# HGRN2 intra-chunk score matmuls: how each 64-by-64 diagonal block is issued in stage1

A Trainium2 kernel in Tile, reviewed for correctness before it was run.

## The reference

~~~python
import math
import jax, jax.numpy as jnp
from jax import lax
import numpy as np
D_MODEL = 2048
BATCH = 1
SEQ = 256
DEPTH = 2
N_MIXERS = 2
N_ATTN = (DEPTH + 1) // 2
N_HGRN = DEPTH // 2
ATTN_HEAD_DIM = 64
ATTN_HEADS = D_MODEL // ATTN_HEAD_DIM
ATTN_KV_HEADS = ATTN_HEADS // 8
ATTN_GROUP = ATTN_HEADS // ATTN_KV_HEADS
WINDOW = 128
BLOCK = 128
ATTN_Q_DIM = ATTN_HEADS * ATTN_HEAD_DIM
ATTN_KV_DIM = ATTN_KV_HEADS * ATTN_HEAD_DIM
ATTN_IN_DIM = ATTN_Q_DIM + 2 * ATTN_KV_DIM
ATTN_SCALE = 1.0 / math.sqrt(ATTN_HEAD_DIM)
HGRN_EXPAND = 128
HGRN_HEADS = D_MODEL // HGRN_EXPAND
HGRN_DK = HGRN_EXPAND
HGRN_DV = D_MODEL // HGRN_HEADS
HGRN_FDIM = HGRN_HEADS * HGRN_DK
HGRN_IDIM = HGRN_HEADS * HGRN_DV
HGRN_IN_DIM = 2 * HGRN_FDIM + 2 * HGRN_IDIM
HGRN_SCALE = 1.0 / math.sqrt(HGRN_DK)
CHUNK = 64
D_FF = 4 * D_MODEL
N_MOD = 6
EPS = 1e-6
kernel_name = "hybrid_swa_hgrn2_block"
def rms_norm(x, gain):
    xf = x.astype(jnp.float32)
    y = xf * lax.rsqrt(jnp.mean(xf * xf, axis=-1, keepdims=True) + EPS)
    return (y * gain.astype(jnp.float32)).astype(x.dtype)
def modulate(h, shift, scale):
    return h * (1.0 + scale[:, None, :]) + shift[:, None, :]
def alibi_slopes(n_heads):
    return jnp.exp2(-8.0 * jnp.arange(1, n_heads + 1, dtype=jnp.float32) / n_heads)
def swa_sink_attention(h, w_in, w_out, q_gain, k_gain, sinks):
    B, T, _ = h.shape
    nb = T // BLOCK
    proj = h @ w_in
    q, k, v = jnp.split(proj, [ATTN_Q_DIM, ATTN_Q_DIM + ATTN_KV_DIM], axis=-1)
    q = rms_norm(q.reshape(B, T, ATTN_HEADS, ATTN_HEAD_DIM), q_gain)
    k = rms_norm(k.reshape(B, T, ATTN_KV_HEADS, ATTN_HEAD_DIM), k_gain)
    v = v.reshape(B, T, ATTN_KV_HEADS, ATTN_HEAD_DIM)
    q = q.reshape(B, nb, BLOCK, ATTN_KV_HEADS, ATTN_GROUP, ATTN_HEAD_DIM)
    def band(a):
        ap = jnp.pad(a, ((0, 0), (BLOCK, 0), (0, 0), (0, 0)))
        ap = ap.reshape(B, nb + 1, BLOCK, ATTN_KV_HEADS, ATTN_HEAD_DIM)
        return jnp.concatenate([ap[:, :-1], ap[:, 1:]], axis=2)
    kb, vb = band(k), band(v)
    logits = jnp.einsum('bnqkgd,bnskd->bnkgqs', q, kb,
                        preferred_element_type=jnp.float32) * ATTN_SCALE
    kpos = jnp.arange(2 * BLOCK)
    dist = (jnp.arange(BLOCK) + BLOCK)[:, None] - kpos[None, :]
    in_band = (dist >= 0) & (dist < WINDOW)
    s_abs = (jnp.arange(nb) * BLOCK - BLOCK)[:, None, None] + kpos[None, None, :]
    valid = in_band[None] & (s_abs >= 0)
    slopes = alibi_slopes(ATTN_HEADS).reshape(ATTN_KV_HEADS, ATTN_GROUP)
    alibi = -slopes[:, :, None, None] * jnp.abs(dist).astype(jnp.float32)
    logits = jnp.where(valid[None, :, None, None], logits + alibi, -jnp.inf)
    sink = jnp.broadcast_to(
        sinks.astype(jnp.float32).reshape(1, 1, ATTN_KV_HEADS, ATTN_GROUP, 1, 1),
        logits.shape[:-1] + (1,))
    probs = jax.nn.softmax(jnp.concatenate([logits, sink], axis=-1), axis=-1)[..., :-1]
    out = jnp.einsum('bnkgqs,bnskd->bnqkgd', probs.astype(vb.dtype), vb)
    return out.reshape(B, T, ATTN_Q_DIM) @ w_out
def hgrn2_mixer(h, w_in, w_out, o_gain, lower_bound):
    B, T, _ = h.shape
    nc = T // CHUNK
    proj = (h @ w_in).astype(jnp.float32)
    q, f, v, g = jnp.split(proj, [HGRN_FDIM, 2 * HGRN_FDIM, 2 * HGRN_FDIM + HGRN_IDIM], axis=-1)
    q = jax.nn.silu(q) * HGRN_SCALE
    forget = lower_bound + (1.0 - lower_bound) * jax.nn.sigmoid(f)
    k = 1.0 - forget
    logf = jnp.log(forget)
    def to_chunks(a, d):
        return a.reshape(B, nc, CHUNK, HGRN_HEADS, d)
    q, k, logf = to_chunks(q, HGRN_DK), to_chunks(k, HGRN_DK), to_chunks(logf, HGRN_DK)
    v = to_chunks(v, HGRN_DV)
    b = jnp.cumsum(logf, axis=2)
    piv = b[:, :, CHUNK // 2 - 1:CHUNK // 2]
    causal = jnp.tril(jnp.ones((CHUNK, CHUNK), dtype=bool))
    a = jnp.einsum('bnchd,bnshd->bnhcs', q * jnp.exp(b - piv), k * jnp.exp(piv - b))
    a = jnp.where(causal, a, 0.0)
    o_intra = jnp.einsum('bnhcs,bnshv->bnchv', a, v)
    b_last = b[:, :, -1]
    upd = jnp.einsum('bnshd,bnshv->nbhdv', k * jnp.exp(b_last[:, :, None] - b), v)
    decay = jnp.exp(b_last).transpose(1, 0, 2, 3)
    def step(state, inp):
        dec, u = inp
        return dec[..., None] * state + u, state
    s0 = jnp.zeros((B, HGRN_HEADS, HGRN_DK, HGRN_DV), jnp.float32)
    _, s_before = lax.scan(step, s0, (decay, upd))
    o_inter = jnp.einsum('bnchd,nbhdv->bnchv', q * jnp.exp(b), s_before)
    o = (o_intra + o_inter).reshape(B, T, HGRN_HEADS, HGRN_DV)
    o = rms_norm(o, o_gain) * jax.nn.silu(g).reshape(B, T, HGRN_HEADS, HGRN_DV)
    return o.reshape(B, T, HGRN_IDIM).astype(h.dtype) @ w_out
def squared_relu_mlp(h, w1, w2):
    a = jax.nn.relu(h @ w1)
    return (a * a) @ w2
def setup_inputs(seed: int = 0) -> dict:
    key = jax.random.key(seed)
    ks = jax.random.split(key, 17)
    nrm = jax.random.normal
    f32 = jnp.float32
    x = nrm(ks[0], (BATCH, SEQ, D_MODEL), f32)
    c = nrm(ks[1], (BATCH, D_MODEL), f32)
    mod_w = nrm(ks[2], (DEPTH, D_MODEL, N_MOD * D_MODEL), f32) * (0.5 * D_MODEL ** -0.5)
    mod_b = nrm(ks[3], (DEPTH, N_MOD * D_MODEL), f32) * 0.02
    norm_mix = 1.0 + 0.05 * nrm(ks[4], (DEPTH, D_MODEL), f32)
    norm_mlp = 1.0 + 0.05 * nrm(ks[5], (DEPTH, D_MODEL), f32)
    attn_w_in = nrm(ks[6], (N_ATTN, D_MODEL, ATTN_IN_DIM), f32) * D_MODEL ** -0.5
    attn_w_out = nrm(ks[7], (N_ATTN, ATTN_Q_DIM, D_MODEL), f32) * ATTN_Q_DIM ** -0.5
    attn_q_gain = 1.0 + 0.05 * nrm(ks[8], (N_ATTN, ATTN_HEAD_DIM), f32)
    attn_k_gain = 1.0 + 0.05 * nrm(ks[9], (N_ATTN, ATTN_HEAD_DIM), f32)
    attn_sinks = nrm(ks[10], (N_ATTN, ATTN_HEADS), f32)
    hgrn_w_in = nrm(ks[11], (N_HGRN, D_MODEL, HGRN_IN_DIM), f32) * D_MODEL ** -0.5
    hgrn_w_out = nrm(ks[12], (N_HGRN, HGRN_IDIM, D_MODEL), f32) * HGRN_IDIM ** -0.5
    hgrn_o_gain = 1.0 + 0.05 * nrm(ks[13], (N_HGRN, HGRN_HEADS, HGRN_DV), f32)
    hgrn_lb_logits = 0.5 * nrm(ks[14], (DEPTH, HGRN_FDIM), f32)
    mlp_w1 = nrm(ks[15], (DEPTH, D_MODEL, D_FF), f32) * D_MODEL ** -0.5
    mlp_w2 = nrm(ks[16], (DEPTH, D_FF, D_MODEL), f32) * D_FF ** -0.5
    return {"x": x, "c": c, "mod_w": mod_w, "mod_b": mod_b,
            "norm_mix": norm_mix, "norm_mlp": norm_mlp,
            "attn_w_in": attn_w_in, "attn_w_out": attn_w_out,
            "attn_q_gain": attn_q_gain, "attn_k_gain": attn_k_gain, "attn_sinks": attn_sinks,
            "hgrn_w_in": hgrn_w_in, "hgrn_w_out": hgrn_w_out, "hgrn_o_gain": hgrn_o_gain,
            "hgrn_lb_logits": hgrn_lb_logits, "mlp_w1": mlp_w1, "mlp_w2": mlp_w2}
def reference(x, c, mod_w, mod_b, norm_mix, norm_mlp, attn_w_in, attn_w_out,
              attn_q_gain, attn_k_gain, attn_sinks, hgrn_w_in, hgrn_w_out, hgrn_o_gain,
              hgrn_lb_logits, mlp_w1, mlp_w2):
    lb_p = jax.nn.softmax(hgrn_lb_logits.astype(jnp.float32), axis=0)
    lower_bounds = jnp.cumsum(lb_p, axis=0) - lb_p[0]
    cond = jax.nn.silu(c)
    for i in range(DEPTH):
        mod = cond @ mod_w[i] + mod_b[i]
        sh1, sc1, g1, sh2, sc2, g2 = jnp.split(mod, N_MOD, axis=-1)
        h = modulate(rms_norm(x, norm_mix[i]), sh1, sc1)
        j = i // N_MIXERS
        if i % N_MIXERS == 0:
            y = swa_sink_attention(h, attn_w_in[j], attn_w_out[j], attn_q_gain[j],
                                   attn_k_gain[j], attn_sinks[j])
        else:
            y = hgrn2_mixer(h, hgrn_w_in[j], hgrn_w_out[j], hgrn_o_gain[j], lower_bounds[i])
        x = x + g1[:, None, :] * y
        h = modulate(rms_norm(x, norm_mlp[i]), sh2, sc2)
        x = x + g2[:, None, :] * squared_relu_mlp(h, mlp_w1[i], mlp_w2[i])
    return x
_first_inputs = setup_inputs
def setup_inputs(seed=0):
    import zlib
    import numpy as np
    out = dict(_first_inputs(seed))
    spreads = {}
    factors = {}
    for name, (base, spread) in spreads.items():
        noise = np.random.default_rng([zlib.crc32(name.encode()), seed]).standard_normal(out[name].shape)
        drawn = base * np.exp(spread * noise) if base else spread * noise
        out[name] = __import__('jax').numpy.asarray(drawn.astype(out[name].dtype))
    for name, factor in factors.items():
        out[name] = (out[name] * factor).astype(out[name].dtype)
    return out
_narrow_inputs = setup_inputs
def setup_inputs(seed=0):
    out = dict(_narrow_inputs(seed))
    wider = {'norm_mix': 4.44,
     'attn_q_gain': 12.0,
     'attn_k_gain': 12.0,
     'hgrn_o_gain': 6.59,
     'hgrn_lb_logits': 7.19}
    for name, times in wider.items():
        mean = out[name].mean()
        out[name] = (mean + times * (out[name] - mean)).astype(out[name].dtype)
    return out
_drawn_inputs = setup_inputs
def setup_inputs(seed=0):
    import zlib
    import numpy as np
    out = dict(_drawn_inputs(seed))
    spreads = {}
    factors = {}
    for name, (base, spread) in spreads.items():
        noise = np.random.default_rng([zlib.crc32(name.encode()), seed]).standard_normal(out[name].shape)
        drawn = base * np.exp(spread * noise) if base else spread * noise
        out[name] = __import__('jax').numpy.asarray(drawn.astype(out[name].dtype))
    for name, factor in factors.items():
        out[name] = (out[name] * factor).astype(out[name].dtype)
    return out
~~~

## The kernel before

This version passed the check below.

Parts that the change does not touch are left out, as marked.

~~~python
from contextlib import ExitStack
import concourse.bass as bass
import concourse.tile as tile
from concourse import mybir
from concourse._compat import with_exitstack
F32 = mybir.dt.float32
F32R = mybir.dt.float32r
I32 = mybir.dt.int32
BF16 = mybir.dt.bfloat16
AF = mybir.ActivationFunctionType
ALU = mybir.AluOpType
AX = mybir.AxisListType
P = 128
T = 256
D = 2048
KB = 16
F = 8192
NCHUNK = F // D
EPS = 1e-6
HEADS = 32
HD = 64
NQ = 16
HG = 16
NRAW = 5
LAG = 2
DT = 3
DV = 1
UN = 3
NB = 3
NW = 5
NCST = 553
LEAD = 2
GPS = 2
EE = 2
SE = 4
GD = 2
class Queue:
    def __init__(self, tc, engine, last, pin):
        self.tc, self.engine, self.last, self.pin = tc, engine, last, pin
    def __getattr__(self, name):
        fn = getattr(self.engine, name)
        def call(*args, **kw):
            r = fn(*args, **kw)
            if self.pin and self.last[:1]:
                self.tc.add_manual_dep(
# ... lines 46 to 52 left out
def trunk(ctx, tc, a, out):
# ... lines 54 to 56 left out
    last = []
    pe, pep = Queue(tc, nc.tensor, last, False), Queue(tc, nc.tensor, last, True)
    const = ctx.enter_context(tc.tile_pool(name="const", bufs=1))
    wpool = ctx.enter_context(tc.tile_pool(name="wpool", bufs=NW))
    xpool = ctx.enter_context(tc.tile_pool(name="xpool", bufs=1))
    tmp = ctx.enter_context(tc.tile_pool(name="tmp", bufs=2))
    psum = ctx.enter_context(tc.tile_pool(name="psum", bufs=1, space=bass.MemoryType.PSUM))
    cst = const.tile([P, NCST], F32, tag="cst", name="cst")
    sp.dma_start(out=cst, in_=a["cst"])
    cond = const.tile([P, D], F32, tag="cond", name="cond")
    xt = [xpool.tile([P, 4, T], F32, tag=f"x{k}", name=f"x{k}") for k in range(4)]
    X = [xt[k // 4][:, k % 4, :] for k in range(KB)]
# ... lines 69 to 82 left out
    ones = const.tile([P, P], F32, tag="ones", name="ones")
    dve.memset(ones, 1.0)
    epsc = const.tile([P, 1], F32, tag="epsc", name="epsc")
    dve.memset(epsc, EPS)
    mods = const.tile([P, 2, 96], F32, tag="mods", name="mods")
    cth = const.tile([P, KB], F32, tag="cth", name="cth")
# ... lines 89 to 91 left out
    for i in range(4):
        cd = tmp.tile([P, 4, P], F32, tag="w", name="cd", bufs=3)
# ... lines 94 to 96 left out
        cb = psum.tile([P, 2 * T], F32, tag="mm", name="cb", bufs=5)
        pe.matmul(cb, lhsT=ones, rhs=cd, start=True, stop=True)
        act.copy(out=cond[:, i * 2 * T:(i + 1) * 2 * T], in_=cb)
    lb = const.tile([P, HG], F32, tag="lb", name="lb")
    om = const.tile([P, HG], F32, tag="om", name="om")
# ... lines 102 to 143 left out
    KH = KB // 2
# ... lines 145 to 156 left out
    NO = len(order)
# ... lines 158 to 180 left out
    W = {}
    ready = set()
    def load_to(p):
        while st["load"] <= p and st["load"] < len(seq):
            e = seq[st["load"]]
            r = wpool.tile([P, D], F32, tag="raw", name="raw", bufs=NRAW)
# ... lines 187 to 195 left out
    def prep_one():
# ... lines 197 to 213 left out
        else:
            W[e[1]] = []
            for i in range(2):
                part = r[:, i * (D // 2):(i + 1) * (D // 2)]
                wh = wpool.tile([P, D // 2], F32R, tag="wh", name="wh")
                wl = wpool.tile([P, D // 2], F32R, tag="wl", name="wl")
# ... lines 220 to 226 left out
    def gemv(l, col, q, r):
# ... lines 228 to 233 left out
        if q == 3:
            row = wt(2 * T)
            act.copy(out=row, in_=gv)
            def fin():
                tp = psum.tile([P, 4, P], F32, tag="sp", name="gt", bufs=2)
                for j in range(4):
                    pep.transpose(tp[:, j, :], row[:, j * P:(j + 1) * P], ident)
                dve.tensor_reduce(out=mods[:, l, col:col + 4],
                                  in_=tp.rearrange("p j (g c) -> p j g c", c=32)[:, :, :, 0],
# ... lines 243 to 253 left out
    class Feed:
# ... lines 255 to 264 left out
        def need(self, upto):
            while self.k < upto:
# ... lines 267 to 270 left out
                self.poll(upto)
    def ahead(extra, must=True):
        w = min(st["w"] + extra, len(wpos) - 1)
        while st["prep"] <= wpos[w]:
# ... lines 275 to 291 left out
    def mmtile():
        return psum.tile([P, 2 * T], F32, tag="mm", name="mm", bufs=5)
# ... lines 294 to 323 left out
    def mm_u(op, evac):
# ... lines 325 to 332 left out
        sc = tmp.tile([P, 1], F32, tag="swc", name="swc", bufs=4)
# ... lines 334 to 412 left out
    def wt(cols=T, name="w"):
        return tmp.tile([P, cols], F32, tag="w", name=name, bufs=3)
# ... lines 415 to 422 left out
    def norm_first():
        ss = psum.tile([P, T], F32, tag="pv", name="ss", bufs=1)
# ... lines 425 to 429 left out
        nstate["ss"] = tmp.tile([P, T], F32, tag="rbs", name="ssum", bufs=1)
        act.copy(out=nstate["ss"], in_=ss)
        return norm_finish(quad)
    def norm_add(kb):
        if kb == 0:
            nstate["ss"] = tmp.tile([P, T], F32, tag="rbs", name="ssum", bufs=1)
# ... lines 436 to 440 left out
    def norm_rstd(sumcol=ones[:, :1]):
        ss = psum.tile([P, 2], F32, tag="sp", name="sst", bufs=2)
        for b in range(2):
            pe.matmul(ss[:, b:b + 1], lhsT=nstate["ss"][:, b * P:(b + 1) * P], rhs=sumcol,
                      start=True, stop=True)
        sm = tmp.tile([P, 8], F32, tag="nsm", name="nsm")
        dve.tensor_scalar(out=sm[:, 0:2], in0=ss, scalar1=1.0 / D, scalar2=EPS,
                          op0=ALU.mult, op1=ALU.add)
        rsqrt(sm[:, 0:2], sm[:, 2:4], sm[:, 4:6], sm[:, 6:8])
        dg = tmp.tile([P, T], F32, tag="dg", name="dg", bufs=1)
# ... lines 451 to 454 left out
    def norm_bcast():
        rb = psum.tile([P, T], F32, tag="sp", name="rb", bufs=2)
        pe.matmul(rb, lhsT=ones, rhs=nstate["dg"], start=True, stop=True)
        rbs = tmp.tile([P, T], F32, tag="rbs", name="rbs", bufs=1)
        act.copy(out=rbs, in_=rb)
# ... lines 460 to 463 left out
    gsc = const.tile([P, 4, KB], F32, tag="gsc", name="gsc")
# ... lines 465 to 476 left out
    def make_h(l, half, rbs, kb, s):
        sh = SH1 if half == 0 else SH2
        g = l * 2 + half
        t = tmp.tile([P, T], F32, tag="ht", name="ht", bufs=2)
# ... lines 481 to 489 left out
    def optile(s, kb, dt=F32R):
        return xpool.tile([P, 2 * T + 2], dt, tag=f"{s}{kb}", name=f"{s}{kb}")
# ... lines 492 to 499 left out
    def start_u(l, half, n=KB):
        sh = SH1 if half == 0 else SH2
        c = mods[:, l, sh * 16: sh * 16 + n]
        sw = tmp.tile([P, KB, 2], F32R, tag="sw", name="swt", bufs=1)
# ... lines 504 to 529 left out
    H = feed.H
    ahead(LAG - 1, False)
    O = [None] * KB
    with tc.tile_pool(name="attn", bufs=2) as ap:
        distf = wt()
        pool_q.dma_start(out=distf, in_=a["dist"])
        distb = ap.tile([P, 384], BF16, tag="dist", name="distb", bufs=1)
        act.copy(out=distb[:, :P], in_=distf[:, P:])
        act.copy(out=distb[:, P:], in_=distf)
        identb = ap.tile([P, P], BF16, tag="identb", name="identb", bufs=1)
        act.copy(out=identb, in_=ident)
        kz = [ap.tile([P, T], F32, tag=f"kz{g}", name=f"kz{g}", bufs=1) for g in range(4)]
        vnat = ap.tile([P, 2, T], F32, tag="vnat", name="vnat", bufs=1)
        kqs = ap.tile([P, 1], F32, tag="kqs", name="kqs", bufs=1)
# ... lines 544 to 554 left out
        def head_rstd(sqs, mul):
            ss = psum.tile([P, T], F32, tag="sp", name="ssq", bufs=2)
            for u, sq in enumerate(sqs):
                pep.matmul(ss[32 * u:32 * u + 32, :], lhsT=sel, rhs=sq, start=True, stop=True)
            n = 32 * len(sqs)
            sc = wt()
            act.copy(out=sc[:n], in_=ss[:n])
            box = {}
            def fin():
                tp = psum.tile([P, 2, P], F32, tag="sp", name="sst", bufs=2)
                for b in range(2):
                    pep.transpose(tp[:, b, :n], sc[:n, b * P:(b + 1) * P], ident[:n, :n])
                v = ap.tile([P, 4, 16], F32, tag="qw", name="qw", bufs=2)
                m = 2 * n // 16
# ... lines 569 to 582 left out
        def spread(rx):
            rb = psum.tile([P, 2 * T], F32, tag="sp", name="rbk", bufs=2)
            for i in range(4):
                pep.transpose(rb[:, i * P:(i + 1) * P], rx[:, i * P:(i + 1) * P], ident)
            return rb
        def evac_k(ps, part):
# ... lines 589 to 598 left out
            def f3(rx):
# ... lines 600 to 603 left out
                for g in range(4):
                    j, hh = divmod(g, 2)
                    act.copy(out=kz[g][sl[hh], :], in_=kn[sl[hh], j, :])
                    pool_q.dma_start(out=kz[g][sl[1 - hh], :], in_=kn[sl[hh], j, :])
                kdone.append(True)
            later(1, f1)
        sqs = []
        def evac_q(i, ps, part):
# ... lines 612 to 630 left out
            def f3(rxs, k):
                rb = spread(rxs[k])
                q = parts[i + 1 + k]
                dve.tensor_tensor(out=q, in0=q, in1=rb, op=ALU.mult)
                rq[i - 1 + k] = True
            later(1, f1)
        def pair(n):
            g = n // 4
            qt = qts.pop(n)
            Ss = [psum.tile([P, 384], F32, tag="mm", name="S", bufs=5) for _ in range(2)]
            for S in Ss:
                pep.matmul(S, lhsT=identb, rhs=distb, start=True, stop=False)
            for b in range(2):
                for hh in range(2):
                    pep.matmul(Ss[hh][:, cut[b]], lhsT=qt[sl[hh], b * P:(b + 1) * P],
                               rhs=kz[g][sl[hh], :(b + 1) * P], start=False, stop=(b == 1))
            sm = ap.tile([P, 5, 4], F32, tag="asm", name="asm", bufs=4)
# ... lines 648 to 678 left out
        def pair_t(n):
            PTs, Ls = [], probs.pop(n)
            for hh in range(2):
                pt = psum.tile([P, 384], F32, tag="sp", name="pt", bufs=2)
                for i in range(3):
                    pep.transpose(pt[:, i * P:(i + 1) * P], Ls[hh][:, i * P:(i + 1) * P], ident)
                PT = tmp.tile([P, 384], F32, tag="ht", name="PT", bufs=2)
                act.copy(out=PT, in_=pt)
                PTs.append(PT)
            turned[n] = PTs
        def pair_v(n):
            g, PTs = n // 4, turned.pop(n)
            pv = psum.tile([P, T], F32, tag="pv", name="pv", bufs=1)
            vc = slice(g * HD, (g + 1) * HD)
            for hh in range(2):
                pep.matmul(pv[sl[hh], :], lhsT=vnat[:, 0, vc], rhs=PTs[hh][:, :T],
                          start=True, stop=False)
            for hh in range(2):
                pep.matmul(pv[sl[hh], P:], lhsT=vnat[:, 1, vc], rhs=PTs[hh][:, T:],
                          start=False, stop=True)
            o = optile("o", n)
            hilo(o, pv)
# ... lines 701 to 778 left out
    def open_mlp(mp, A, relu2):
# ... lines 780 to 782 left out
        sums = mp.tile([P, KB], F32, tag="sums", name="sums")
# ... lines 784 to 794 left out
        def res(n):
            mm_std(O, evac_res(0, G1, n), fold=True)
            if n == KB - 1:
                later(1, s0)
        for i, (kind, n) in enumerate(order):
            if i == NO:
# ... lines 801 to 804 left out
                U = ustate["U"]
# ... lines 806 to 810 left out
            part = mp.tile([P, 2 * T], F32, tag=f"acc{n}", name=f"part{n}")
# ... lines 812 to 828 left out
            t2 = wt(2 * T)
            dve.tensor_tensor(out=t2.rearrange("p (a b) -> p a b", b=T),
                              in0=parts[p].rearrange("p (a b) -> p a b", b=T),
                              in1=box["rbs"].unsqueeze(1).to_broadcast([P, 2, T]), op=ALU.mult)
            def ev(ps):
                for u in range(2):
                    t = t2[:, u * T:(u + 1) * T]
                    n = 2 * p + u
                    dve.scalar_tensor_tensor(out=t, in0=ps[:, u * T:(u + 1) * T], scalar=sums[:, n:n + 1],
                                             in1=t, op0=ALU.add, op1=ALU.add)
                    relu2(A, n, t)
            mm_half(H, 1, ev)
            more_h(p, p + 1)
        return H
    def mlp_layer(l, H, last):
        mp_name = f"mlp{l}"
        with tc.tile_pool(name=mp_name, bufs=1) as mp:
            acc2 = [None] * 8
            acc = [None] * KB
            def acc_tile(n):
                if n % 2 == 0:
                    acc2[n // 2] = mp.tile([P, 2 * T], F32, tag=f"acc{n // 2}", name=f"acc{n // 2}")
                acc[n] = acc2[n // 2][:, (n % 2) * T:(n % 2 + 1) * T]
            def relu2(A, n, t):
                dve.scalar_tensor_tensor(out=t, in0=t, scalar=0.0, in1=t, op0=ALU.max, op1=ALU.mult)
                A[n] = optile(sets[1], n)
                hilo(A[n], t)
            def evac1(A, n):
                def f(ps):
                    t = wt()
                    total(ps, t)
                    relu2(A, n, t)
                return f
            def evac2(c, n, fold):
                def f(ps):
                    if c == 0:
                        acc_tile(n)
                        total(ps, acc[n])
                        return
                    if not fold:
                        t = wt()
                        act.copy(out=t, in_=ps[:, T:])
                        dve.tensor_tensor(out=acc[n], in0=acc[n], in1=t, op=ALU.add)
                    dve.tensor_tensor(out=acc[n], in0=ps[:, :T], in1=acc[n], op=ALU.add)
                    if c == NCHUNK - 1:
                        dve.scalar_tensor_tensor(
                            out=X[n], in0=acc[n], scalar=mods[:, l, G2 * 16 + n: G2 * 16 + n + 1],
                            in1=X[n], op0=ALU.mult, op1=ALU.add)
                        if last:
                            act.dma_start(out=out[n], in_=X[n])
                        else:
                            finish_x(n)
                return f
            for c in range(NCHUNK):
                A = [None] * KB
                n0 = 0
                if c == 0 and l == 0:
                    H = open_mlp(mp, A, relu2)
                    n0 = 16
                elif c == 0:
                    H, n0 = start_phase(l, 1, UN,
                                        lambda i: mp.tile([P, T], F32, tag=f"ud{i}", name=f"ud{i}"),
                                        A.__setitem__)
                    for n in range(n0):
                        t = A[n]
                        dve.scalar_tensor_tensor(out=t, in0=t, scalar=0.0, in1=t,
                                                 op0=ALU.max, op1=ALU.mult)
                        A[n] = optile(sets[1], n)
                        hilo(A[n], t)
                for n in range(n0, 16):
                    mm_std(H, evac1(A, n))
                if c == NCHUNK - 1:
                    prep_mods(l, G2)
                    mod_bias(l, G2)
                    if not last:
                        prep_mods(1, SH1)
                        prep_mods(1, SC1)
                        mod_prep(1, 0)
                        start_u(1, 0)
                for n in range(16):
                    fold = c == NCHUNK - 1 and n == 15
                    mm_std(A, evac2(c, n, fold), fold=fold)
            flush()
    def start_phase(l, half, count, alloc, sink):
        U = ustate["U"]
        ustate["next"] = None
        sets.reverse()
        H, done, box = [], [], {}
        def more_h(n):
            for k in range(len(H), min(KB, n)):
                H.append(make_h(l, half, box["rbs"], k, 0))
        def s2():
            box["rbs"] = norm_bcast()
        def s1():
            norm_rstd()
            later(NB, s2)
        def s0():
            norm_add(KB - 1)
            later(1, s1)
        later(1, s0)
        def evac():
            while done:
                i, ps, sc = done.pop(0)
                t = alloc(i)
                dve.tensor_tensor(out=t, in0=ps, in1=box["rbs"], op=ALU.mult)
                dve.tensor_scalar(out=t, in0=t, scalar1=sc, scalar2=None, op0=ALU.add)
                sink(i, t)
        for i in range(count):
            mm_u(U, lambda ps, sc: done.append((i, ps, sc)))
            if i > 0:
                evac()
                more_h(6 * i)
        more_h(KB)
        return H, count
    mlp_layer(0, None, False)
    hpool = ctx.enter_context(ExitStack())
    hp = hpool.enter_context(tc.tile_pool(name="hgrn", bufs=1))
    cmask = hp.tile([P, T], I32, tag="cmask", name="cmask")
    pool_q.dma_start(out=cmask, in_=a["cmask"])
    at = [hp.tile([P, T], F32, tag=f"at{i}", name=f"at{i}") for i in range(2)]
    aps = [psum.tile([P, T], F32, tag="mm", name="A", bufs=5) for _ in range(2)]
    for t in at + aps:
        dve.memset(t, 0.0)
    O = [None] * KB
    fk, gts, vns, cur = {}, {}, {}, {}
    def htile(name, bufs=1, cols=T):
        return hp.tile([P, cols], F32, tag=name, name=name, bufs=bufs)
    def c4(t):
        return t.rearrange("p (c s) -> p c s", s=64)
    def c2(t):
        return t.rearrange("p (c s) -> p c s", s=P)
    def f_tile(h):
        if h % 2 == 0:
            cur["fl"] = htile("fl", 2, 2 * T)
            cur["kk"] = htile("kk", 2, 2 * T)
        c = slice((h % 2) * T, (h % 2 + 1) * T)
        fk[h] = (cur["fl"][:, c], cur["kk"][:, c])
        return fk[h][0]
    def g_tile(h):
        gts[h] = htile("g", 3)
        return gts[h]
    def evac_f(h):
        fl, kk = cur["fl"], cur["kk"]
        if h % 2 == 1:
            act.activation(out=fl, in_=fl, func=AF.Sigmoid)
            for j in (h - 1, h):
                dve.tensor_scalar(out=fk[j][0], in0=fk[j][0], scalar1=om[:, j:j + 1],
                                  scalar2=lb[:, j:j + 1], op0=ALU.mult, op1=ALU.add)
            dve.tensor_scalar(out=kk, in0=fl, scalar1=-1.0, scalar2=1.0, op0=ALU.mult, op1=ALU.add)
            act.activation(out=fl, in_=fl, func=AF.Ln)
            for j in (h - 1, h):
                for b in range(2):
                    blk = fk[j][0][:, b * P:(b + 1) * P]
                    dve.tensor_tensor_scan(out=blk, data0=ones, data1=blk, initial=0.0,
                                           op0=ALU.mult, op1=ALU.add)
    def evac_g(h):
        g = gts[h]
        th = wt()
        act.activation(out=th, in_=g, func=AF.Tanh, scale=0.5)
        dve.scalar_tensor_tensor(out=g, in0=th, scalar=1.0, in1=g, op0=ALU.add, op1=ALU.mult)
        dve.tensor_scalar(out=g, in0=g, scalar1=0.5, scalar2=ogain[:, h:h + 1],
                          op0=ALU.mult, op1=ALU.mult)
    def evac_hq(h, ps):
        q = htile("q", 1)
        total(ps, q)
        th = wt()
        act.activation(out=th, in_=q, func=AF.Tanh, scale=0.5)
        dve.scalar_tensor_tensor(out=q, in0=th, scalar=1.0, in1=q, op0=ALU.add, op1=ALU.mult)
        b, kk = fk.pop(h)
        sc = 0.5 * P ** -0.5
        bp = tmp.tile([P, T], F32, tag="dg", name="bp", bufs=1)
        bx = tmp.tile([P, T], F32, tag="ht", name="bx", bufs=2)
        qa, ka = htile("qa"), htile("ka")
        qb, kd = htile("qb", 1, P), htile("kd", 1, P)
        dve.tensor_tensor(out=c4(bp), in0=c4(b), in1=c4(b)[:, :, 31:32].to_broadcast([P, 4, 64]),
                          op=ALU.subtract)
        dve.tensor_tensor(out=c2(bx), in0=c2(b), in1=c2(b)[:, :, 63:64].to_broadcast([P, 2, P]),
                          op=ALU.subtract)
        act.activation(out=qa, in_=bp, func=AF.Exp)
        act.activation(out=ka, in_=bp, func=AF.Exp, scale=-1.0)
        act.activation(out=c2(bx)[:, :, :64], in_=c2(bx)[:, :, :64], func=AF.Exp, scale=-1.0)
        act.activation(out=c2(bx)[:, :, 64:], in_=c2(bx)[:, :, 64:], func=AF.Exp)
        act.activation(out=kd, in_=b[:, :P], func=AF.Exp, scale=-1.0, bias=b[:, P - 1:P])
        act.activation(out=qb, in_=b[:, P:], func=AF.Exp)
        dve.scalar_tensor_tensor(out=qa, in0=q, scalar=sc, in1=qa, op0=ALU.mult, op1=ALU.mult)
        dve.tensor_tensor(out=ka, in0=kk, in1=ka, op=ALU.mult)
        dve.tensor_tensor(out=c2(bx)[:, :, :64], in0=c2(kk)[:, :, :64], in1=c2(bx)[:, :, :64],
                          op=ALU.mult)
        dve.scalar_tensor_tensor(out=c2(bx)[:, :, 64:], in0=c2(q)[:, :, 64:], scalar=sc,
                                 in1=c2(bx)[:, :, 64:], op0=ALU.mult, op1=ALU.mult)
        dve.tensor_tensor(out=kd, in0=kk[:, :P], in1=kd, op=ALU.mult)
        dve.scalar_tensor_tensor(out=qb, in0=q[:, P:], scalar=sc, in1=qb, op0=ALU.mult, op1=ALU.mult)
        later(5, lambda: stage1(h, qa, ka, bx, kd, qb))
    def stage1(h, qa, ka, bx, kd, qb):
        A = aps[h % 2]
        tp = psum.tile([P, P], F32, tag="sp", name="tp", bufs=2)
        pep.transpose(tp, kd, ident)
        for b in range(2):
            for c in (2 * b, 2 * b + 1):
                r0, c0 = (c % 2) * 64, c * 64
                pep.matmul(A[r0:r0 + 32, c0:c0 + 64], lhsT=ka[:, c0:c0 + 32], rhs=qa[:, c0:c0 + 64],
                          start=True, stop=True)
                pep.matmul(A[r0 + 32:r0 + 64, c0 + 32:c0 + 64], lhsT=ka[:, c0 + 32:c0 + 64],
                          rhs=qa[:, c0 + 32:c0 + 64], start=True, stop=True)
            pep.matmul(A[:64, b * P + 64:(b + 1) * P], lhsT=bx[:, b * P:b * P + 64],
                      rhs=bx[:, b * P + 64:(b + 1) * P], start=True, stop=True)
        kt = htile("kt", 1, P)
        act.copy(out=kt, in_=tp)
        dve.copy_predicated(at[h % 2], cmask, A)
        later(2, lambda: stage2(h, kt, qb))
    def stage2(h, kt, qb):
        vn = vns[h // 2]
        vc = slice((h % 2) * P, (h % 2 + 1) * P)
        up = psum.tile([P, P], F32, tag="sp", name="up", bufs=2)
        pep.matmul(up, lhsT=kt, rhs=vn[:, 0, vc], start=True, stop=True)
        S = htile("S", 1, P)
        act.copy(out=S, in_=up)
        on = psum.tile([P, 2, P], F32, tag="pv", name="on", bufs=1)
        A = at[h % 2]
        for b in range(2):
            pep.matmul(on[:, b, :], lhsT=A[:, b * P:(b + 1) * P], rhs=vn[:, b, vc],
                      start=(b == 0), stop=False)
        later(1, lambda: stage3(h, on, qb, S))
    def stage3(h, on, qb, S):
        pep.matmul(on[:, 1, :], lhsT=qb, rhs=S, start=False, stop=True)
        sm = tmp.tile([P, 8], F32, tag="hsm", name="hsm", bufs=2)
        ob = tmp.tile([P, T], F32, tag="rbs", name="ob", bufs=1)
        for b in range(2):
            act.activation(out=ob[:, b * P:(b + 1) * P], in_=on[:, b, :], func=AF.Square,
                           accum_out=sm[:, b:b + 1])
        dve.tensor_scalar(out=sm[:, 0:2], in0=sm[:, 0:2], scalar1=1.0 / P, scalar2=EPS,
                          op0=ALU.mult, op1=ALU.add)
        rsqrt(sm[:, 0:2], sm[:, 2:4], sm[:, 4:6], sm[:, 6:8])
        for b in range(2):
            act.activation(out=ob[:, b * P:(b + 1) * P], in_=on[:, b, :], func=AF.Copy,
                           scale=sm[:, 2 + b:3 + b])
        later(12, lambda: stage4(h, ob))
    def stage4(h, ob):
        ot = psum.tile([P, T], F32, tag="sp", name="ot", bufs=2)
        for b in range(2):
            pep.transpose(ot[:, b * P:(b + 1) * P], ob[:, b * P:(b + 1) * P], ident)
        g = gts.pop(h)
        dve.tensor_tensor(out=g, in0=ot, in1=g, op=ALU.mult)
        O[h] = optile(sets[1], h)
        hilo(O[h], g)
    def evac_fg(r, h, ps):
        if r < 2:
            total(ps, f_tile(h))
            evac_f(h)
        else:
            total(ps, g_tile(h))
            evac_g(h)
    H, n0 = start_phase(1, 0, 4, lambda i: f_tile(i) if i < 2 else g_tile(i - 2),
                        lambda i, t: evac_f(i) if i < 2 else evac_g(i - 2))
    first, other = "ffggvvqq", "ffgvvqgq"
    for i in range(n0, 64):
        G, r = divmod(i, 8)
        kinds = first if G == 0 else other
        h = 2 * G + kinds[:r].count(kinds[r])
        if kinds[r] in "fg":
            mm_std(H, lambda ps: evac_fg(0 if kinds[r] == "f" else 2, h, ps))
        elif kinds[r] == "q":
            mm_std(H, lambda ps: evac_hq(h, ps))
        elif h == 2 * G:
            ps = mmtile()
            mm_v(H, 0, ps, True, False)
            ahead(LAG - 1)
        else:
            mm_v(H, 1, ps, False, True)
            vn = hp.tile([P, 2, T], F32, tag="vn", name="vn", bufs=2)
            act.copy(out=vn.rearrange("p a b -> p (a b)"), in_=ps)
            vns[G] = vn
            ahead(LAG - 1)
    mod_bias(1, G1)
    prep_mods(1, SH2)
    prep_mods(1, SC2)
    mod_prep(1, 1)
    start_u(1, 1)
    cnt = iter(range(2))
    mm_std(O, lambda ps: evac_res(1, G1, next(cnt))(ps), count=2, fold=True)
    flush()
    hpool.close()
    for n in range(2, KB):
        mm_std(O, evac_res(1, G1, n), fold=True)
    flush()
    mlp_layer(1, None, True)
def layout(inputs):
    import numpy as np
    def units(w, nk):
        k, n = w.shape
        u = w.reshape(nk, KB, P, n // P, P).transpose(3, 0, 2, 1, 4)
        return np.ascontiguousarray(u.reshape((n // P) * nk, P, D))
    f = np.float32
    i = {k: np.asarray(v) for k, v in inputs.items()}
    r = {}
    r["x"] = np.ascontiguousarray(i["x"][0].T.reshape(4, 4, P, T).transpose(0, 2, 1, 3))
    def gset(col):
        g = i["mod_w"][0][:, col * P:(col + 4) * P].reshape(4, 4, P, 2 * T)
        return g.transpose(0, 2, 1, 3).reshape(4, P, D)
    r["mod_g"] = np.stack([gset(c) for c in (0, 4, 8, 12, 32, 36, 40, 44)])
    r["mod_w"] = np.ascontiguousarray(i["mod_w"].transpose(0, 2, 1).reshape(2, 96, P, D))
    gs = np.stack([i["norm_mix"][0], i["norm_mlp"][0], i["norm_mix"][1], i["norm_mlp"][1]])
    def halves(u):
        n = u.shape[0]
        v = u.reshape(n // 2, 2, P, 2, D // 2).transpose(3, 0, 2, 1, 4)
        return np.ascontiguousarray(v.reshape(2, n // 2, P, D))
    def vpairs(w):
        v = w.reshape(2, KB // 2, P, w.shape[1] // T, T).transpose(3, 0, 2, 1, 4)
        return np.ascontiguousarray(v.reshape(-1, 2, P, D))
    win = i["attn_w_in"][0]
    ku, qu, wv = units(win[:, D:D + T], 1), units(win[:, :D], 1), win[:, D + T:]
    def quarter(k0):
        c = slice(k0 * P, (k0 + 4) * P)
        kv = [*ku[:, :, c], wv[k0 * P:(k0 + 4) * P].reshape(4, P, T).transpose(1, 0, 2).reshape(P, 4 * T)]
        q = qu[:, :, c].reshape(4, 4, P, 4 * P).transpose(0, 2, 1, 3).reshape(4, P, D)
        return np.concatenate([np.concatenate(kv, 1)[None], q], 0)
    r["ainq"] = np.stack([quarter(k0) for k0 in range(0, KB, 4)])
    wo = i["attn_w_out"][0]
    r["aoutk"] = np.ascontiguousarray(
        wo[:, :4 * P].reshape(4, 4, P, 4 * P).transpose(0, 2, 1, 3).reshape(4, P, D))
    r["aout"] = units(wo[:, 4 * P:], 1)
    hu = units(i["hgrn_w_in"][0], 1)
    hv = vpairs(i["hgrn_w_in"][0][:, 2 * D:3 * D])
    hs = []
    for h in range(0, HG, 2):
        v = [hv[h // 2, 0], hv[h // 2, 1]]
        hs += [hu[16 + h], hu[17 + h], hu[48 + h]]
        hs += [hu[49 + h], *v, hu[h], hu[h + 1]] if h == 0 else [*v, hu[h], hu[49 + h], hu[h + 1]]
    r["hin"] = np.stack(hs)
    r["hout"] = units(i["hgrn_w_out"][0], 1)
    m1 = units(i["mlp_w1"][0], 1)
    r["m1h"] = halves(m1[:16])
    r["mlp1a"] = np.ascontiguousarray(m1[16:])
    r["mlp1b"] = units(i["mlp_w1"][1], 1)
    r["mlp2"] = np.stack([units(i["mlp_w2"][l], NCHUNK) for l in range(2)])
    kg, qg = i["attn_k_gain"][0], i["attn_q_gain"][0]
    sel = np.zeros((P, 2), f)
    sel[:HD, 0] = 1
    sel[HD:, 1] = 1
    slope = 2.0 ** (-8.0 * np.arange(1, HEADS + 1) / HEADS)
    rows = np.concatenate([i["attn_sinks"][0], (-slope).astype(f), (slope * slope / HD).astype(f),
                           np.full(4, 1.0 / HD, f)])
    cst = [i["c"].reshape(KB, P).T, np.eye(P, dtype=f), sel,
           (np.arange(P) % 32 == 0).astype(f).reshape(P, 1),
           np.stack([np.concatenate([kg, kg]), np.concatenate([qg, qg])], 1),
           i["hgrn_o_gain"][0].T,
           np.broadcast_to(rows, (P, rows.size)),
           i["hgrn_lb_logits"].reshape(2, HG, P).transpose(2, 0, 1).reshape(P, 2 * HG),
           gs.reshape(4, KB, P).transpose(2, 0, 1).reshape(P, 4 * KB),
           i["mod_b"].reshape(2, 96, P).transpose(2, 0, 1).reshape(P, 192)]
    r["cst"] = np.concatenate(cst, 1)
    q = np.arange(P)[:, None]
    s = np.arange(P)[None, :]
    ok = s <= q
    cur = np.where(ok, -(q - s), -1e38)
    prev = np.where(s > q, -(q + P - s), -1e38)
    r["dist"] = np.concatenate([prev, cur], 1).astype(f)
    cm = np.arange(P)[:, None] <= np.arange(P)[None, :]
    r["cmask"] = np.concatenate([cm, cm], 1).astype(np.int32)
    return r
def kernel(**inputs):
    import numpy as np
    import concourse.bacc as bacc
    from concourse.bass_utils import run_bass_kernel_spmd
    r = layout(inputs)
    nc = bacc.Bacc("TRN2", target_bir_lowering=False, num_devices=1)
    arrays, a = {}, {}
    for name, v in r.items():
        key = f"in_{name}_dram"
        arrays[key] = v
        a[name] = nc.dram_tensor(key, v.shape, mybir.dt.from_np(v.dtype), kind="ExternalInput").ap()
    out = nc.dram_tensor("out_dram", (KB, P, T), F32, kind="ExternalOutput").ap()
    with tile.TileContext(nc) as tc:
        trunk(tc, a, out)
    res = run_bass_kernel_spmd(nc, [arrays], core_ids=[0])
    o = np.asarray(res.results[0]["out_dram"]).reshape(D, T)
    return np.ascontiguousarray(o.T).reshape(1, T, D)
~~~

## The change

Each diagonal 64-key by 64-query block of the HGRN2 intra-chunk scores was built from two matmuls, one for each 32-key half. The change issues one matmul per block, with all 64 key columns of `ka` stationary and all 64 query columns of `qa` moving. That removes four PE instructions per head. The non-causal part of the block is still dropped by `copy_predicated` with `cmask`, so the scores used downstream should stay the same.

~~~diff
--- before.py
+++ after.py
@@ -1025,12 +1025,10 @@
         pep.transpose(tp, kd, ident)
         for b in range(2):
             for c in (2 * b, 2 * b + 1):
                 r0, c0 = (c % 2) * 64, c * 64
-                pep.matmul(A[r0:r0 + 32, c0:c0 + 64], lhsT=ka[:, c0:c0 + 32], rhs=qa[:, c0:c0 + 64],
+                pep.matmul(A[r0:r0 + 64, c0:c0 + 64], lhsT=ka[:, c0:c0 + 64], rhs=qa[:, c0:c0 + 64],
                           start=True, stop=True)
-                pep.matmul(A[r0 + 32:r0 + 64, c0 + 32:c0 + 64], lhsT=ka[:, c0 + 32:c0 + 64],
-                          rhs=qa[:, c0 + 32:c0 + 64], start=True, stop=True)
             pep.matmul(A[:64, b * P + 64:(b + 1) * P], lhsT=bx[:, b * P:b * P + 64],
                       rhs=bx[:, b * P + 64:(b + 1) * P], start=True, stop=True)
         kt = htile("kt", 1, P)
         act.copy(out=kt, in_=tp)
~~~

## The check

The check is the build for the chip, then a run in the instruction-level simulator with its race detector on. The run must end, and the outputs must be finite and agree with the reference within bounds. The ways it can end:

A. it passes
B. a data race: two accesses to the same memory (SBUF, PSUM or DRAM) that nothing orders, a PSUM bank conflict among them
C. a semaphore race: a wait that different increments can meet, or an increment or clear that is not ordered with a wait and can change what the wait sees
D. deadlock or hang: instructions wait on each other for ever, whether the build finds the cycle, the simulator stops, or the run times out
E. NaN or inf turns up in an output or on the way
F. wrong values: finite, but they differ from the reference by more than the check allows
G. a read of memory that was never written or still holds another tile's data, or an access out of bounds
H. the build refuses the kernel: no space, an operand or instruction that the hardware rules do not allow, or a check of the builder such as low-precision accumulation
I. the chip stops the program with an error

## The review, before the run

**What the edit newly computes.** The old pair wrote keys 0-31 against all 64 queries and keys 32-63 against queries 32-63. The corner with keys 32-63 and queries 0-31 was never a matmul output. It kept the zero from `for t in at + aps: dve.memset(t, 0.0)`. The new matmul fills that corner. It is entirely non-causal, so only its magnitude matters.

**Magnitude of the corner (least trusted).** `bp` is `b` minus its value at chunk position 31, `qa` carries exp(bp) and `ka` carries exp(-bp).
- `b` falls with time. In the corner both factors therefore exceed one, and their product is exp(b_q - b_s) with q < s.
- Each factor spans about 32 steps, so the factors stay finite. The product spans up to 63 steps, and fp32 overflows near exp(88.7).
- Every old block kept at least one factor bounded by one, or had both factors from the same 32-step half.

**Estimate from the inputs.**
- `hgrn_lb_logits` is widened by 7.19, so the difference of the two logit rows has a standard deviation near 5. About 15-18% of the 2048 channels then have a lower bound under 0.01, and the forget gate there is close to sigmoid(f).
- f varies over tokens with a standard deviation near 1.05. It also has a per-channel offset near 0.36, from the shift and the common part of x.
- With zero offset the mean of -log sigmoid is about 0.815 per step, or 51 over 63 steps.
- At offset -0.95 it is about 1.38 per step, or 87. Chunk noise of about 5.5 brings the largest of four chunks near 92.
- The prefactors (silu(q) times 0.088, and k) cost about 3 to 4 in the exponent, so overflow needs about 92.
- Roughly 350 low-bound channels at about 0.6% each give around two overflowing channels. Overflow is likely, not certain.

**Does the mask save it?** `dve.copy_predicated(at[h % 2], cmask, A)` reads all of `A`, corner included. A true predicated write leaves the zero in `at`, and the final output could stay finite. The reference masks its own large values the same way with `where`. The PSUM result would still be non-finite on the way, and any finiteness check on matmul results or operands trips there. The attention code's use of -1e38 instead of -inf fits a design that avoids non-finite intermediates. The old split cost extra PE instructions and bought nothing except avoiding this corner.

**Checked and safe.**
- Shapes: `lhsT` is 128x64, `rhs` is 128x64, and the output is 64 partitions at start 0 or 64. The `bx` matmul beside it already uses a 64-partition output.
- Indices: `r0, c0 = (c % 2) * 64, c * 64` gives rows 0 or 64 and columns 0, 64, 128, 192. No block overlaps the `bx` output, which covers rows 0-63 at columns `b*P+64:(b+1)*P`.
- Written bits: every matmul into `A` uses `start=True, stop=True`. As the Trainium skill's "PSUM — Partial Sum Buffer" says, such a start clears bits and not data, and nothing here accumulates.
- Unwritten reads: rows 64-127 at columns `b*P:b*P+64` still hold the memset zero. The new matmul writes more of `A`, never less.
- Ordering: Tile tracks `A` from PE write to DVE read and back to the PE write two heads later. The edit adds no accessor.
- Slots: `aps` still holds two of the five `mm` slots, and no allocation or tag changes, so no new deadlock.
- Queue pins: `pep.matmul` still goes through the same wrapper, with fewer instructions in the chain.
- Causal values: each causal entry is the same 128-channel dot product as before. `at` is written only where `cmask` is set, so finite results would match.

**Chances.** A 0.27, B 0.01, C 0.005, D 0.01, E 0.66, F 0.02, G 0.01, H 0.01, I 0.005.

Forecast: E

## The result

The version produced NaN or inf.

~~~text
NonfiniteError: A_11106 has 4 nonfinite elements, 0.01220703125%
~~~

## Why

**The fault.** The line at fault is the merged matmul in `stage1`: `pep.matmul(A[r0:r0 + 64, c0:c0 + 64], lhsT=ka[:, c0:c0 + 64], rhs=qa[:, c0:c0 + 64],`. For each 64-step chunk it computes the full 64-by-64 block. The earlier pair computed keys 0-31 against queries 0-63, and keys 32-63 against queries 32-63. The one region now computed that was not before is the corner of keys 32-63 against queries 0-31.

**Arithmetic of the corner.** In `evac_hq`, `bp` is `b` minus its value at chunk position 31. `qa` is exp(bp) times the scaled silu of `q`, and `ka` is exp(-bp) times `kk`. `b` is a running sum of logs of a forget gate below one, so it falls with position.

- For a query before 31, exp(bp) exceeds one.
- For a key after 31, exp(-bp) exceeds one.
- In the corner one channel's product carries exp(b_q - b_s) with q < s. This spans up to 63 steps, at query 0 and key 63.

fp32 overflows near exp(88.7). Without the prefactors, a mean of about 1.41 per step over 63 steps reaches that. The small prefactors raise it to roughly 1.46. Each factor spans at most 32 steps, so `qa` and `ka` can be finite while their product is not.

The old blocks avoided this. Early keys against late queries multiply two exponentials that are at most one. Early against early, and late against late, span at most 31 steps.

**How the message fits.** 4 elements are 0.01220703125% of 32768, which is 128 × 256. That is the size of the PSUM tile made with `name="A"` in `aps`. The message names that tile and not `qa`, `ka` or an output.

Every other entry of `A` is the same dot product, or the same zero from the memset, as in the version that passed. The four elements therefore lie in the new corners, provided the check used the same inputs.

**Why the mask does not help.** Within each 128-column half, the corner rows exceed the corner columns, so `cmask` is false there. `dve.copy_predicated(at[h % 2], cmask, A)` is meant to leave the zero in `at`. The overflow happens earlier, when the matmul writes `A`, and the mask applies only afterwards.

**Repair.** The smallest repair is to restore the two earlier matmuls per block, with 32 keys each and the second limited to queries 32-63. That text is the kernel before the change, which passed the check.

It is a cure: the overflowing products are never formed, and the corner of `A` keeps the zero from `for t in at + aps: dve.memset(t, 0.0)`. The `bx` matmul, the transpose of `kd`, the copy to `kt` and the later stages have nothing to do with it.

**Not settled.** The message does not say which head or chunk is hit, or whether the elements are inf or NaN. A single product past the range could give inf. The run stopped at `A`, so it does not show whether the final output would have stayed finite.

## On a chip

The same overflow is to be expected on a chip, since the skill's TensorE page has matmuls accumulate in FP32 into PSUM. By the code the corner is masked off before any later use, and the next matmul into it, two heads later, uses `start=True`, so if the predicated copy truly skips masked elements the output could be unharmed. No page or run shown tests that copy with inf or NaN, so harm to the result is neither shown nor excluded.

## The review in hindsight

The review forecast E and was right. The deciding step was to ask which elements of `A` the edit newly computes, and then to bound them: "The product spans up to 63 steps, and fp32 overflows near exp(88.7)."

It also separated the two questions that a mask invites. The final output could survive through `copy_predicated`, yet "The PSUM result would still be non-finite on the way". The tool objected at exactly that tile.

The estimate of overflowing channels rested on assumed spreads of the gate inputs, and the review said the overflow was "likely, not certain". The count of four bad elements neither confirms nor refutes the estimate of about two channels. No real flaw shows in the reasoning.

## What to carry to other kernels

When a change merges matmuls over a causal or banded block, list the output elements that are computed now and were not before, and bound their size even if a mask discards them later. With factors scaled about a pivot, such as exp(b - piv) and exp(piv - b), check the product on the non-causal side over its whole span against the fp32 limit near exp(88.7), because both factors can be finite while the product is not. A mask applied after the matmul does not keep the PSUM tile finite, and a split that looks redundant may be what keeps the large corner from being formed.
